# A change to a kernel

A Trainium2 kernel in raw Bass. Each change is traced through the code before it is run; then its result is given, and at the end why.

## The inputs

From the reference program:

~~~python
D_MODEL = 1024
BATCH = 1
SEQ = 256
DEPTH = 2
DEC_BATCH = 1
DEC_SEQ = 64
PAST_LEN = 128
CHUNK = 64
H_A = 4
DK_A = 128
DV_A = 128
CONV_W = 4
H_B = 4
DH_B = 64
BAND_CHUNKS = 8
REL_CLIP = 128
H_C = 4
DK_C = 64
DV_C = 64
ROPE_BASE = 10000.0
D_FF = 2816
EPS = 1e-6
NEG_INF = -1e30
MIX_A = H_A * DV_A
MIX_B = H_B * DH_B
MIX_C = H_C * DV_C
MIX = MIX_A + MIX_B + MIX_C
CONV_DIM = 2 * H_A * DK_A + H_A * DV_A
BAND = BAND_CHUNKS * CHUNK
IN_SIZES = (CONV_DIM, MIX_A, H_A, H_A, MIX_B, MIX_B, MIX_B, H_C * DK_C, H_C * DK_C, MIX_C, MIX_C)
IN_COLS = sum(IN_SIZES)
kernel_name = "hybrid_streaming_encoder_step"
_drawn_inputs = setup_inputs
def setup_inputs(seed: int = 0) -> dict:
    key = jax.random.key(seed)
    ks = jax.random.split(key, 32)
    f32 = jnp.float32
    nrm = lambda k, shape, scale: jax.random.normal(k, shape, f32) * scale
    band_len = min(BAND, PAST_LEN)
    dt = jnp.exp(jax.random.uniform(ks[20], (DEPTH, H_A), f32, math.log(1e-3), math.log(1e-1)))
    return {
        "x_prompt": nrm(ks[0], (BATCH, SEQ, D_MODEL), 1.0),
        "x_sample": nrm(ks[1], (DEC_BATCH, DEC_SEQ, D_MODEL), 1.0),
        "state_gdn": nrm(ks[2], (DEPTH, DEC_BATCH, H_A, DK_A, DV_A), DK_A ** -0.5),
        "state_conv": nrm(ks[3], (DEPTH, DEC_BATCH, CONV_W - 1, CONV_DIM), 1.0),
        "cache_band_k": nrm(ks[4], (DEPTH, DEC_BATCH, band_len, H_B, DH_B), 1.0),
        "cache_band_v": nrm(ks[5], (DEPTH, DEC_BATCH, band_len, H_B, DH_B), 1.0),
        "state_ret": nrm(ks[6], (DEPTH, DEC_BATCH, H_C, DK_C, DV_C), 0.5),
        "norm_ffn1": 1.0 + nrm(ks[7], (DEPTH, D_MODEL), 0.02),
        "w_ffn1_gate": nrm(ks[8], (DEPTH, D_MODEL, D_FF), D_MODEL ** -0.5),
        "w_ffn1_up": nrm(ks[9], (DEPTH, D_MODEL, D_FF), D_MODEL ** -0.5),
        "w_ffn1_down": nrm(ks[10], (DEPTH, D_FF, D_MODEL), D_FF ** -0.5),
        "norm_mix": 1.0 + nrm(ks[11], (DEPTH, D_MODEL), 0.02),
        "w_in": nrm(ks[12], (DEPTH, D_MODEL, IN_COLS), D_MODEL ** -0.5),
        "conv_w": nrm(ks[13], (DEPTH, CONV_W, CONV_DIM), CONV_W ** -0.5),
        "a_log": jnp.log(jax.random.uniform(ks[14], (DEPTH, H_A), f32, 1.0, 16.0)),
        "dt_bias": dt + jnp.log(-jnp.expm1(-dt)),
        "gdn_norm": 1.0 + nrm(ks[15], (DEPTH, DV_A), 0.02),
        "rel_bias": nrm(ks[16], (DEPTH, H_B, 2 * REL_CLIP + 1), 0.1),
        "w_out": nrm(ks[17], (DEPTH, MIX, D_MODEL), MIX ** -0.5),
        "norm_ffn2": 1.0 + nrm(ks[18], (DEPTH, D_MODEL), 0.02),
        "w_ffn2_gate": nrm(ks[19], (DEPTH, D_MODEL, D_FF), D_MODEL ** -0.5),
        "w_ffn2_up": nrm(ks[21], (DEPTH, D_MODEL, D_FF), D_MODEL ** -0.5),
        "w_ffn2_down": nrm(ks[22], (DEPTH, D_FF, D_MODEL), D_FF ** -0.5),
        "norm_final": 1.0 + nrm(ks[23], (D_MODEL,), 0.02),
    }
def setup_inputs(seed=0):
    import zlib
    import numpy as np
    out = dict(_drawn_inputs(seed))
    spreads = {}
    factors = {'norm_ffn1': 3.756,
     'gdn_norm': 22.617,
     'rel_bias': 23.104,
     'norm_ffn2': 5.332,
     'norm_final': 8.48,
     'cache_band_k': 3.996,
     'cache_band_v': 3.036}
    for name, (base, spread) in spreads.items():
        noise = np.random.default_rng([zlib.crc32(name.encode()), seed]).standard_normal(out[name].shape)
        drawn = base * np.exp(spread * noise) if base else spread * noise
        out[name] = jnp.asarray(drawn.astype(out[name].dtype))
    for name, factor in factors.items():
        out[name] = (out[name] * factor).astype(out[name].dtype)
    return out
~~~

## The kernel

This version passes the check below. Parts that the changes do not touch are left out, as marked.

~~~python
from contextlib import ExitStack
import math
import numpy as np
import concourse.bass as bass
from concourse import mybir
F32 = mybir.dt.float32
F32R = mybir.dt.float32r
ACT = mybir.ActivationFunctionType
ALU = mybir.AluOpType
AX_X = mybir.AxisListType.X
P = 128
DEPTH, D_MODEL, D_FF = 2, 1024, 2816
SEQ, DEC = 256, 64
T = SEQ + DEC
PAST = 128
EPS = 1e-6
NEG = -1e30
KD = D_MODEL // P
KF = D_FF // P
NJ = KF // 2
H = 4
CONV_W, CONV_DIM = 4, 1536
CB = CONV_DIM // P
IN_COLS = 3848
TAIL0 = 2048
REL = 257
PAD = CONV_W - 1
UPW = PAD + SEQ + PAD + DEC
CW = UPW - PAD
TILES = [(0, 0, 128), (128, 128, 128), (256, 256 + PAD, 64)]
LN_EXP = "natural_log_exp_and_others"
RAW, SPLIT = 3, 2
SLOT = 2048
DOWN_K = KF // 2
U_FFN = 2 * NJ + 2 * KD
U_FFN1, U_IN, U_OUT, U_FFN2 = 0, U_FFN, U_FFN + 16, U_FFN + 20
UNITS = 2 * U_FFN + 20
assert UNITS % RAW == 0
R_F1, R_MIX, R_F2, R_CONV, R_GDN, R_STATE, R_FINAL = 0, 8, 16, 24, 72, 73, 109
NPAR = 117
G_ROW = {"f1": R_F1, "mix": R_MIX, "f2": R_F2, "fin": R_FINAL}
BUFFERS = ("vb", "kt", "aT", "Vt", "U", "Us", "Vn", "Ysb", "lm")
PAR_LOADS = 6
FIRST_CONSTS = 2 * P + 2
IN_UNITS = [("qb", 0, 2056), ("kb", 0, 2312), ("tail", 0, TAIL0), ("conv", 2, 512), ("conv", 3, 768),
# ... lines 46 to 48 left out
UNIT_OF = {unit[:2]: n for n, unit in enumerate(IN_UNITS)}
TAIL = UNIT_OF["tail", 0]
CONV_SEQ = [i for kind, i, _ in IN_UNITS if kind == "conv"]
CONV_POS = {i: at for at, i in enumerate(CONV_SEQ)}
PARTS = 4
HB, QB = 64, 32
LEVELS = {t: [s for s in (2, 4, 8, 16, 32, 64) if s < L] for t, (_, _, L) in enumerate(TILES)}
def work(text):
    return [tuple(int(x) if x.isdigit() else x for x in word.split(":")) for word in text.split()]
PE_WORK = work("""
part:0:0 part:0:1 stat part:0:2 bkc part:0:3 part:1:0 part:1:1 part:1:2 part:1:3 part:2:0 part:2:1 part:3:0 ba
part:3:1 part:3:2 part:3:3 part:4:0 sB:0 sA:0 part:4:1 part:4:2 part:4:3 part:5:0 dcol part:5:1 ss:4 part:5:2
ss:5 part:5:3 part:6:0 part:6:1 ss:6 D:1 D:0 part:6:2 ss:7 part:6:3 part:7:0 part:7:1 btok:0 part:7:2 pT:0
part:7:3 D:2 part:8:0 sB:1 sA:1 part:8:1 part:8:2 part:8:3 G:2 btok:1 G:1 G:0 part:9:0 part:9:1 ss:0 btok:2
part:9:2 T1:2 T1:0 T1:1 Y:2:2 Y:0:2 oB:0 pT:1 part:9:3 sB:2 Z:0:2 Z:2:2 Y:1:2 ss:1 part:10:0 sA:2 Y:2:4 Y:0:4
Z:1:2 part:10:1 kt:0 part:10:2 oB:1 Z:0:4 Y:1:4 Z:2:4 part:10:3 part:11:0 ss:2 part:11:1 ss:3 pT:2 sA:3 Y:0:8
Z:1:4 sB:3 part:11:2 QK:2 part:11:3 Y:2:8 Y:1:8 Z:0:8 oB:2 QK:0 part:12:0 part:12:1 Z:1:8 Y:0:16 Z:2:8 part:12:2
# ... lines 66 to 72 left out
ACT_WORK = work("""
# ... lines 74 to 82 left out
DVE_WORK = work("""
# ... lines 84 to 94 left out
POOL_WORK = work("""
# ... lines 96 to 98 left out
def ranks(*orders):
    out = {}
    for order in orders:
        seen = {}
        for step in order:
            seen[step[0]] = seen.get(step[0], 0) + 1
            out[step] = seen[step[0]]
    return out
RANK = ranks(PE_WORK, ACT_WORK, DVE_WORK, POOL_WORK)
SPLIT_ORDER = (4, 5, 6, 7, 0, 1, 2, 3)
LO_SLOT = {4: 6, 5: 7, 6: 0, 7: 1, 0: 2, 1: 3, 2: 4, 3: 5}
PER_TILE = ("vt", "D", "G", "QK", "kt", "T1", "Y", "Z", "kS", "vn", "o", "Su", "on", "btok", "ctok", "cqk", "cqx", "oC", "R",
            "eD", "lm", "t1", "y", "as", "ktv", "vtv", "vnv", "osq", "Suv", "rno", "btv", "oCv", "ug",
            "lmx", "U", "W", "z", "aT", "qs", "kSv", "og", "zg", "ctv", "cqv", "cqw", "qd", "Rv")
def small_uses():
    yield ("stat", 0)
    for s in PE_WORK:
        if s == ("stat",):
            yield ("stat", 1)
        elif s[0] not in ("part", "proj"):
            yield s
    yield ("stat", 2)
STORES = 10
USE = {key: (i % 4, i // 4) for i, key in enumerate(small_uses())}
Y_BANKS = (0, 1, 4, 5, 6, 7)
BANK_USES = [sum(k == n for k, _ in USE.values()) for n in range(4)]
def unit_cols(u):
    if u == U_IN + TAIL:
        return KD * P
    return DOWN_K * P if any(u0 + 2 * NJ <= u < u0 + U_FFN for u0 in (U_FFN1, U_FFN2)) else SLOT
PER_LAYER = dict(hh_f1=8, hl_f1=8, sq_f1=0, sum_f1=0, hh_mix=8, hl_mix=8, sq_mix=8, sum_mix=7, hh_f2=8, hl_f2=8, sq_f2=4,
                 sum_f2=4, o_hi_done=8, o_lo_done=8, rstd_done=3, gate_normed=22, gate_silu=22, gate_scaled=22,
                 product=22, act_hi_done=22, act_lo_done=22, x_ffn1=8, x_out=4, x_ffn2=8, hi_half=16, lo_half=16,
                 unit_out=16, pads_zero=1, state_kept=6, tap0_done=6, conv_done=12, last_kept=6, silu_done=6, sq2_done=4,
                 rn_done=8, qk_normed=8, gates_in=1, gates_act=1, gates_done=1, nd_done=1, ed_done=1, spread=3, eD_done=2,
# ... lines 134 to 138 left out
    parts = {}
# ... lines 140 to 163 left out
    for L in (128, 64):
# ... lines 165 to 171 left out
def build(nc, x_prompt, x_sample, state_gdn, state_conv, cache_k, cache_v, state_ret, norm_ffn1, w_g1, w_u1, w_d1,
          norm_mix, w_in, conv_w, a_log, dt_bias, gdn_norm, rel_bias, w_out, norm_ffn2, w_g2, w_u2, w_d2,
          norm_final, consts, y_prompt, y_sample, p_gdn, p_conv, p_k, p_v, p_ret, s_gdn, s_conv, s_k, s_v, s_ret):
    _, CAT = constants()
    ctx = ExitStack()
    with ctx:
        def sb(name, shape, dt=F32):
            return ctx.enter_context(nc.sbuf_tensor(name, shape, dt))
        def sem(name):
            return ctx.enter_context(nc.semaphore(name))
        bias_row = nc.dram_tensor("bias_row", (H, 384), F32, kind="Internal")
        bias_copies = nc.dram_tensor("bias_copies", (P, H, 384), F32, kind="Internal")
        cst = sb("cst", [P, consts.shape[1]])
        xT = sb("xT", [P, KD, T])
        with ExitStack() as late:
            yg = late.enter_context(nc.sbuf_tensor("yg", [P, KD, T], F32))
        hh = sb("hh", [P, KD, T], F32R)
        hl = sb("hl", [P, KD, T], F32R)
        raw = sb("raw", [P, RAW, SLOT])
        whi = sb("whi", [P, SPLIT, SLOT], F32R)
        wlo = sb("wlo", [P, SPLIT, SLOT], F32R)
        tmp = sb("tmp", [P, 8, CW])
        rstd = sb("rstd", [P, T])
        par_all = sb("par_all", [P, DEPTH, NPAR])
# ... lines 196 to 198 left out
        sS = sb("sS", [P, H, P])
        sR = sb("sR", [P, 2, 64])
        ea = sb("ea", [P, H])
        dtb = sb("dtb", [P, H])
        spare = sb("spare", [P, 6])
        rs = sb("rs", [P, 3])
        with ExitStack() as ffn:
            act_hi = ffn.enter_context(nc.sbuf_tensor("act_hi", [P, KF, T], F32R))
            act_lo = ffn.enter_context(nc.sbuf_tensor("act_lo", [P, KF, T], F32R))
            gs = ffn.enter_context(nc.sbuf_tensor("gs", [P, 2, T], F32))
            prod = ffn.enter_context(nc.sbuf_tensor("prod", [P, 2, T], F32))
        with ExitStack() as ends:
            tok = ends.enter_context(nc.sbuf_tensor("tok", [P, 3, D_MODEL], F32))
            parrow = ends.enter_context(nc.sbuf_tensor("parrow", [NPAR, DEPTH, P], F32))
        with ExitStack() as shared:
            up = shared.enter_context(nc.sbuf_tensor("up", [P, 4, UPW], F32))
        with ExitStack() as shared:
            z = shared.enter_context(nc.sbuf_tensor("z", [P, 4, T], F32))
        sb("up_rest", [P, 4 * UPW])
        with ExitStack() as mixed:
            mixed.enter_context(nc.sbuf_tensor("q_rows", [P, 4 * CW + 8], F32))
            o_hi = mixed.enter_context(nc.sbuf_tensor("o_hi", [P, KD, T], F32R))
        qkv = sb("qkv", [P, CB, CW])
        with ExitStack() as mixed:
            o_lo = mixed.enter_context(nc.sbuf_tensor("o_lo", [P, KD, T], F32R))
# ... lines 224 to 232 left out
        GX, AX, RX, G, NDR, ND, ED = 0, 2, 4, 6, 7, 8, 9
        rn = sb("rn", [P, 2, CW])
        edl = sb("edl", [P, 3, H])
        def square(buf, at=0, n=P):
            return buf.rearrange("p h l -> p (h l)")[:, at:at + H * n].rearrange("p (h l) -> p h l", h=H)
        B = []
        for t in range(2):
            made = dict(vb0=vb0, kt0=kt0)
            if t == 1:
                with ExitStack() as third:
                    whi3 = third.enter_context(nc.sbuf_tensor("whi_third", [P, SLOT], F32R))
# ... lines 244 to 251 left out
        def third_lo(k):
            first, _, rows = LO3[k >= 5]
            return rows[:, (k - first) * 2 * P:(k - first + 1) * 2 * P]
        B[0].update(lm=square(early), Ysb=square(early, H * P, DEC))
        eD = [None, B[1]["Us"], square(early, H * P + H * DEC, DEC)]
        def both(Vn, L):
            v = square(Vn, 0, DEC).rearrange("p h l -> p (h l)").rearrange("p (a h l) -> p a h l", a=2, h=H)
            return v[0:L, 0], v[0:L, 1]
        def joined(Vn):
            return square(Vn, H * DEC, DEC)[0:HB]
        def quarters(L):
            return [slice(QB * c, QB * c + QB) for c in range(L // QB)]
# ... lines 264 to 272 left out
        btv = sb("btv", [P, 3, 256])
        kcT = ck[:, :].rearrange("p (b t) -> p b t", b=2)
        ctk, ctv = ck, cv
        aC = pT[:, :].rearrange("p (h l) -> p h l", h=H)
        oC = prob[:, :].rearrange("p (b l) -> p b l", b=2)
        rsc = sb("rsc", [P, 2, T])
        baT = rsc[0:8, 0, :]
        psum = ctx.enter_context(nc.psum_tensor("psum", [P, 8, 512], F32))
        def C(name, rows=P, cols=None):
            at, n = CAT[name]
            return cst[0:rows, at:at + (cols or n)]
        landed = [sem(f"landed{i}") for i in range(RAW)]
        hi_done = sem("hi_done")
        lo_done = sem("lo_done")
        unit_used = sem("unit_used")
# ... lines 288 to 302 left out
        def marks_of(layer):
            def S(name, n):
                return marks[name], layer * PER_LAYER[name] + n
            return S
        STEP = {n: sem(n) for n in ("act_step", "dve_step", "pool_step")}
        filled = [sem(f"filled{i}") for i in range(4)]
        drained = [sem(f"drained{i}") for i in range(4)]
        END = {n: sem(n) for n in ("hh_fin", "sq_fin", "sum_fin", "y_turned", "token_stat", "rs_done", "y_act", "y_dve",
# ... lines 311 to 316 left out
        def small(key):
            return psum[:, 4 + USE[key][0], :]
        def banks_of(layer):
            def use(key):
                k, n = USE[key]
                return k, layer * BANK_USES[k] + n
            def open_bank(pe, key):
                k, n = use(key)
                if n:
                    pe.wait_ge(drained[k], n)
            def fill(ins, key):
                ins.then_inc(filled[USE[key][0]], 1)
            def wait_filled(eng, key):
                k, n = use(key)
                eng.wait_ge(filled[k], n + 1)
            def wait_drained(eng, key):
                k, n = use(key)
                eng.wait_ge(drained[k], n + 1)
            return open_bank, fill, wait_filled, wait_drained
        class Engine:
            def __init__(self, eng, step):
                self.eng, self.step, self.done = eng, STEP[step], 0
                self.layer, self.counts = 0, {}
            def next_layer(self):
                assert all(n == (self.layer + 1) * PER_LAYER[name] for name, n in self.counts.items()), self.counts
                self.layer += 1
                return self
            def do(self, ins, name=None):
                if name is None:
                    self.done += 1
                    ins.then_inc(self.step, 1)
                    self.eng.wait_ge(self.step, self.done)
                    return
                self.counts[name] = self.counts.get(name, 0) + 1
                ins.then_inc(marks[name], 1)
                self.eng.wait_ge(marks[name], self.counts[name])
            def drain(self, ins, key):
                k, n = USE[key]
                ins.then_inc(drained[k], 1)
                self.eng.wait_ge(drained[k], self.layer * BANK_USES[k] + n + 1)
        def in_turn(eng, first, blocks, last, body):
            for n in range(first):
                body(n, 0)
            assert (blocks - first - last) % 2 == 0
            if blocks - first - last:
                with eng.Fori(0, (blocks - first - last) // 2) as i:
                    body(first, i)
                    body(first + 1, i)
            for n in range(blocks - last, blocks):
                body(n, 0)
        def pairs_of(L):
            return [(slice(HB * a, HB * a + QB), slice(HB * a + QB, HB * a + HB)) for a in range(L // HB)]
        def convs_done(i):
            return max(RANK["conv", i, c] for c in range(2))
        def column(layer, at):
            return par_all[:, layer, at:at + 1]
        def rows_of(n):
            return rstd[:, None, :].to_broadcast([P, n, T])
        block = ctx.enter_context(nc.Block())
        @block.sync
        def _(sp):
            def load(layer, u, src):
                sp.wait_ge(lo_done, layer * UNITS + u + 1)
                n = src.shape[1] * src.shape[2]
                dst = raw[:, u % RAW, 0:n].rearrange("p (k c) -> p k c", k=src.shape[1])
                sp.dma_start(dst, src).then_inc(landed[u % RAW], 16)
            def view(w, layer, row0, rows, col, cols):
                return w[layer, row0:row0 + rows, col:col + cols].rearrange("(k p) c -> p k c", p=P)
            def ffn_units(layer, u0, wg, wu, wd):
                for j in range(NJ):
                    load(layer, u0 + 2 * j, view(wg, layer, 0, D_MODEL, j * 256, 256))
                    load(layer, u0 + 2 * j + 1, view(wu, layer, 0, D_MODEL, j * 256, 256))
                for b in range(KD):
                    for r in range(2):
                        load(layer, u0 + 2 * NJ + 2 * b + r, view(wd, layer, r * DOWN_K * P, DOWN_K * P, b * P, P))
            for t in range(2):
                sp.dma_start(tok[:, t, :], x_prompt[0, t * P:(t + 1) * P, :]).then_inc(x_loaded, 16)
            sp.dma_start(tok[0:DEC, 2, :], x_sample[0]).then_inc(x_loaded, 16)
            for layer in range(DEPTH):
                ffn_units(layer, U_FFN1, w_g1, w_u1, w_d1)
                for n, (kind, _, col) in enumerate(IN_UNITS):
                    load(layer, U_IN + n, view(w_in, layer, 0, D_MODEL, col, P if kind == "tail" else 256))
                for d in range(4):
                    load(layer, U_OUT + d, view(w_out, layer, 0, D_MODEL, d * 256, 256))
                ffn_units(layer, U_FFN2, w_g2, w_u2, w_d2)
            for t, (_, _, L) in enumerate(TILES):
                r0 = 64 if t == 2 else 0
                for half, done in ((0, "y_act"), (1, "y_dve")):
                    sp.wait_ge(END[done], t + 1)
                    cols = slice(half * 512, half * 512 + 512)
                    dst = y_sample[0, :, cols] if t == 2 else y_prompt[0, t * P:(t + 1) * P, cols]
                    sp.dma_start(dst, tok[r0:r0 + L, t, cols]).then_inc(END["y_stored"], 16)
            sp.wait_ge(END["y_stored"], 6 * 16)
        @block.gpsimd
        def _(pool):
            pool.memset(spare[:, 3:4], 0.0).then_inc(lo_done, RAW)
            pool.wait_ge(lo_done, RAW)
            pool.memset(spare[:, 4:5], 0.0).then_inc(unit_used, SPLIT)
            pool.wait_ge(unit_used, SPLIT)
            pool.memset(rs[:, :], 1.0).then_inc(token_rs, 1)
            pool.wait_ge(token_rs, 1)
            def idle(n):
                return pool.tensor_tensor(spare[:, n:n + 1], C("eps"), C("eps"), ALU.add)
            def add_squares(me, S, src, dst, last):
                for k in range(1, last + 1):
                    pool.wait_ge(*S(src, k + 1))
                    me.do(pool.tensor_tensor(tmp[:, 0, 0:T], tmp[:, 0, 0:T], tmp[:, k, 0:T], ALU.add), dst)
            pool.wait_ge(ident_loaded, 16)
# ... lines 425 to 428 left out
            for layer in range(DEPTH):
                S = marks_of(layer)
# ... lines 431 to 439 left out
                for w, dst in ((a_log, ea), (dt_bias, dtb)):
                    pool.dma_start(dst[:, :], w[one].to_broadcast([P, H])).then_inc(gate_loaded, 16)
                pool.dma_start(sS[:, :, :], state_gdn[one].rearrange("a e h k v -> k (a e h) v")
                               ).then_inc(state_loaded, 16)
# ... lines 444 to 468 left out
                stores = 0
                def store(dst, src):
                    nonlocal stores
                    pool.dma_start(dst, src).then_inc(stored, 16)
                    stores += 16
                for step in POOL_WORK:
# ... lines 475 to 483 left out
                    elif kind == "last":
                        pool.wait_ge(*S("unit_out", RANK["out", UNIT_OF["conv", t]]))
                        slot = 2 * (CONV_POS[t] % 2)
                        for s, end in enumerate((PAD + SEQ, UPW)):
                            me.do(pool.tensor_copy(lastc[:, s, :, 2 * t:2 * t + 2].rearrange("p r b -> p b r"),
                                                   up[:, slot:slot + 2, end - PAD:end]), "last_kept" if s else None)
                    elif kind == "ug":
                        L = TILES[t][2]
# ... lines 492 to 543 left out
        def _(pe):
# ... lines 545 to 559 left out
            def third_products(layer):
                pe.wait_ge(lo_done, layer * UNITS + U_OUT + 2 + 1 + RAW)
                for k in range(KD):
                    for b in range(2):
                        out = psum[:, 2 + b, 0:T]
                        wh = whi3[:, (2 * k + b) * P:(2 * k + b + 1) * P]
                        wl = third_lo(k)[:, b * P:(b + 1) * P]
                        pe.matmul(out, wh, o_hi[:, k, :], start=k == 0, stop=False)
                        pe.matmul(out, wh, o_lo[:, LO_SLOT[k], :], start=False, stop=False)
                        mm = pe.matmul(out, wl, o_hi[:, k, :], start=False, stop=k == KD - 1)
                mm.then_inc(unit_used, 1)
            def token_statistics():
                pe.wait_ge(par_loaded, PAR_LOADS * 16)
                pe.wait_ge(x_in, KD)
                for m in range(DEPTH):
                    mm = turn(psum[:, 6 + m, 0:NPAR], parrow[:, m, :])
                mm.then_inc(par_turned, 1)
                key = ("stat", 0)
                for t, (c0, _, L) in enumerate(TILES):
                    pe.wait_ge(spread_rs, t + 1)
                    mm = pe.matmul(small(key)[:, c0:c0 + L], C("ones", L), tmp[0:L, t, 0:L], start=True, stop=True)
                fill(mm, key)
            def statistics(i, summed, n):
                key = ("stat", i)
                open_bank(pe, key)
                pe.wait_ge(*S(summed, n))
                fill(pe.matmul(small(key)[:, 0:T], C("ones"), tmp[:, 0, 0:T], start=True, stop=True), key)
            def ffn_products(layer, u0, f, ready, stat):
                x_done = "x_ffn2" if f else "x_ffn1"
                last = f == 1 and layer == DEPTH - 1
# ... lines 590 to 604 left out
                def act_ready(k0):
                    return lambda k: pe.wait_ge(*S("act_lo_done", NJ * f + (k0 + k) // 2 + 1))
                def down(n, i):
                    u = u0 + 2 * NJ + 2 * n
                    if n == 0:
                        pe.wait_ge(*S("gate_normed", NJ * f + NJ))
                    if n >= 2:
                        pe.wait_ge(*S(x_done, 2 * i + n - 1))
                    products(layer, u, i, DOWN_K, 1, act_hi, act_lo, (2 * f + n % 2,), stop=False,
                             before=None if n else act_ready(0))
                    products(layer, u + 1, i, DOWN_K, 1, act_hi, act_lo, (2 * f + n % 2,), k0=DOWN_K, start=False,
                             before=None if n else act_ready(DOWN_K))
                    if last and n:
                        turn_out(n - 1)
                in_turn(pe, 1, NJ, 0, gate_up)
                in_turn(pe, KD if last else 2, KD, 0 if last else 2, down)
            def turn_out(k):
                pe.wait_ge(END["hh_fin"], k + 1)
                for t, c0 in enumerate((0, P, T - P)):
                    mm = turn(psum[:, Y_BANKS[2 * t + k // 4], (k % 4) * P:(k % 4 + 1) * P], yg[:, k, c0:c0 + P])
                mm.then_inc(END["y_turned"], 1)
            keys_normed = max(RANK["nk", h] for h in range(H, 2 * H))
            def heads(key, L, width, lhs, rhs):
                bank = small(key)
                for h in range(H):
                    mm = pe.matmul(bank[0:L, h * width:(h + 1) * width], lhs(h), rhs(h), start=True, stop=True)
                fill(mm, key)
            def turn(out, src):
                n = src.shape[0]
                return pe.transpose(out, src, C("ident", n, n))
            pe.wait_ge(ident_loaded, 16)
            pe.wait_ge(x_loaded, 64)
            turn(psum[:, 7, 0:KD], parrow[R_F1:R_F1 + KD, 0, :]).then_inc(par_turned, 1)
            for k in range(KD):
                if k == 7:
# ... lines 640 to 643 left out
            for layer in range(DEPTH):
                S = marks_of(layer)
# ... lines 646 to 648 left out
                def first_ready(k):
                    pe.wait_ge(*S("hl_f1", k + 1))
                    if layer == 0:
                        pe.wait_ge(*((first_lo, k + 1) if k < KD - 1 else (lo_done, 1 + RAW)))
                ffn_products(layer, U_FFN1, 0, first_ready, (0, "sum_f1", KD - 1))
                pe.wait_ge(consts_loaded, 16)
                for step in PE_WORK:
                    kind, t = step[0], (step[1] if len(step) > 1 else None)
                    if kind == "part":
                        part, s = step[2], (U_IN + t) % SPLIT
                        nb = 1 if t == TAIL else 2
                        parts = PARTS * nb // 2
                        ks = KD // parts
                        if part == 0 and t >= 2:
                            pe.wait_ge(*S("unit_out", RANK["out", t - 2]))
                        if t and (part == parts // 2 or t == TAIL):
                            pe.wait_ge(lo_done, layer * UNITS + U_IN + t + 1 + RAW)
                        elif t and part == 0:
                            pe.wait_ge(*S("lo_half", t - (t >= TAIL)))
                        for k in range(part * ks, part * ks + ks):
                            if t == 0:
                                pe.wait_ge(*S("hl_mix", k + 1))
                                if k == 0:
                                    pe.wait_ge(lo_done, layer * UNITS + U_IN + 1 + RAW)
                            for b in range(nb):
                                out = psum[:, 2 - 2 * (t % 2) + b, 0:T]
                                at = (k * nb + b) * P
                                wh, wl = whi[:, s, at:at + P], wlo[:, s, at:at + P]
                                pe.matmul(out, wh, hh[:, k, :], start=k == 0, stop=False)
                                pe.matmul(out, wh, hl[:, k, :], start=False, stop=False)
                                mm = pe.matmul(out, wl, hh[:, k, :], start=False, stop=k == KD - 1)
                        if part == parts - 1:
                            mm.then_inc(unit_used, 1)
                        continue
                    if kind == "proj":
                        at = step[2]
                        if at == 0:
                            pe.wait_ge(lo_done, layer * UNITS + U_OUT + t + 1 + RAW)
                            pe.wait_ge(*S("unit_out", RANK["out", 14 + t]))
                        pe.wait_ge(*S("o_lo_done", at + 1))
                        k, s = SPLIT_ORDER[at], (U_OUT + t) % SPLIT
# ... lines 690 to 696 left out
                        if at == KD - 1:
                            mm.then_inc(unit_used, 1)
                        continue
                    if kind == "stat":
# ... lines 701 to 712 left out
                        state, rstate = (pS, pR) if t < 2 else (sS, sR)
                    if kind in ("sA", "sB", "pT", "oB"):
                        b, r = t // 2, slice(64 * (t % 2), 64 * (t % 2) + 64)
                    if kind == "ba":
                        pe.wait_ge(*S("unit_out", RANK["out", TAIL]))
                        for n, (c0, _, L) in enumerate(TILES):
                            mm = turn(bank[0:L, 8 * n:8 * n + 8], baT[:, c0:c0 + L])
                        fill(mm, step)
                    elif kind == "ss":
                        pe.wait_ge(*S("sq2_done", RANK["sq", t // 2]))
                        fill(pe.matmul(bank[:, 0:CW], C("ones"), tmp[:, (t + 4) % 8, :], start=True, stop=True), step)
                    elif kind == "dcol":
                        pe.wait_ge(*S("gates_done", 1))
# ... lines 726 to 876 left out
                    elif kind == "ctok":
                        pe.wait_ge(*S("rope_done", RANK["rotv", 1]))
                        pe.wait_ge(*S("unit_out", RANK["out", UNIT_OF["vc", 0]]))
                        for b in range(2):
                            turn(bank[0:L, b * P:(b + 1) * P], bk[:, b, c0:c0 + L])
# ... lines 882 to 944 left out
        def _(act):
            A = act.activation
            def split_hi(layer, u):
                if u == UNITS:
                    layer, u = layer + 1, 0
                if layer == DEPTH:
                    return
                n = unit_cols(u)
                act.wait_ge(landed[u % RAW], (layer * (UNITS // RAW) + u // RAW + 1) * 16)
                act.wait_ge(unit_used, layer * UNITS + u + 1)
                ins = A(whi[:, u % SPLIT, 0:n], raw[:, u % RAW, 0:n], ACT.Copy)
                ins.then_inc(hi_done, 1)
                act.wait_ge(hi_done, layer * UNITS + u + 1)
            def split_hi_half(layer, u, c, me):
                act.wait_ge(landed[u % RAW], (layer * (UNITS // RAW) + u // RAW + 1) * 16)
                act.wait_ge(unit_used, layer * UNITS + u + 1)
                cols = slice(c * SLOT // 2, (c + 1) * SLOT // 2)
                ins = A(whi[:, u % SPLIT, cols], raw[:, u % RAW, cols], ACT.Copy)
                if c == 0 and u != U_IN + TAIL:
                    me.do(ins, "hi_half")
                else:
                    ins.then_inc(hi_done, 1)
                    act.wait_ge(hi_done, layer * UNITS + u + 1)
            def rsqrt(dst, src, scale, me, key, name, extra=0.0):
                me.drain(A(dst, src, ACT.Ln, bias=C("eps"), scale=scale), key)
                me.do(A(dst, dst, ACT.Exp, bias=extra, scale=-0.5), name)
            def scaled_hi(layer, norm, k, dst, ins_done):
                ins_done(A(dst[:, k, :], xT[:, k, :], ACT.Copy, scale=column(layer, G_ROW[norm] + k)))
            def squares(k, n, ins_done):
                ins_done(A(tmp[:, k:k + n, 0:T], xT[:, k:k + n, :], ACT.Square))
            def marked(me, name):
                return lambda ins: me.do(ins, name)
            def ended(name, value):
                def ins_done(ins):
                    ins.then_inc(END[name], 1)
                    act.wait_ge(END[name], value)
                return ins_done
            def statistics(i, me):
                key = ("stat", i)
                wait_filled(act, key)
                rsqrt(rstd[:, :], small(key)[:, 0:T], 1.0 / D_MODEL, me, key, "rstd_done")
            def ffn(layer, u0, f, stat, norm, me):
                def act_hi_of(n):
                    act.wait_ge(*S("product", NJ * f + n + 1))
                    me.do(A(act_hi[:, 2 * n:2 * n + 2, :], prod[:, :, :], ACT.Copy), "act_hi_done")
                def next_input(n):
                    act.wait_ge(*S("x_ffn2" if f else "x_ffn1", n + 1))
                    if norm == "fin":
                        scaled_hi(layer, norm, n, yg, ended("hh_fin", n + 1))
                        squares(n, 1, ended("sq_fin", n + 1))
                    else:
                        scaled_hi(layer + (norm == "f1"), norm, n, hh, marked(me, "hh_" + norm))
                        squares(n, 1, marked(me, "sq_" + norm))
# ... lines 998 to 1035 left out
            act.wait_ge(x_loaded, 64)
            act.wait_ge(unit_used, SPLIT)
            act.wait_ge(token_rs, 1)
            quarters_of = lambda x: x.rearrange("p (a b) -> p a b", a=4)
            def token_squares(t, L):
                A(tmp[0:L, 4:8, 0:256], quarters_of(tok[0:L, t, :]), ACT.Square, accum_out=rs[0:L, t:t + 1]
                  ).then_inc(token_rs, 1)
                act.wait_ge(token_rs, t + 2)
            token_squares(0, P)
            act.wait_ge(par_turned, 2)
            for k in range(KD):
# ... lines 1047 to 1050 left out
                done, count = (first_hi, k + 1) if k < KD - 1 else (hi_done, 1)
                A(whi[:, 0, k * 256:k * 256 + 256], raw[:, 0, k * 256:k * 256 + 256], ACT.Copy).then_inc(done, 1)
                act.wait_ge(done, count)
                if k in (2, 5):
                    token_squares(k // 2, TILES[k // 2][2])
            A(rs[:, :], rs[:, :], ACT.Ln, bias=C("eps"), scale=1.0 / D_MODEL).then_inc(token_rs, 1)
            act.wait_ge(token_rs, 5)
            A(rs[:, :], rs[:, :], ACT.Exp, scale=-0.5).then_inc(token_rs, 1)
            act.wait_ge(token_rs, 6)
            for layer in range(DEPTH):
                S = marks_of(layer)
# ... lines 1062 to 1067 left out
                for step in ACT_WORK:
# ... lines 1069 to 1242 left out
                    elif kind == "zs":
                        act.wait_ge(*S("unit_out", max(RANK["out", UNIT_OF["z", n]] for n in range(2))))
                        me.do(A(z[:, :, :], z[:, :, :], ACT.Silu), "z_done")
                    elif kind == "gs":
                        act.wait_ge(*S("unit_out", RANK["out", UNIT_OF["gc", 0]]))
                        me.do(A(gc[:, :, :], gc[:, :, :], ACT.Silu), "gc_done")
                    elif kind == "oCv":
# ... lines 1250 to 1279 left out
                def next_rows(d):
                    act.wait_ge(*S("x_out", d + 1))
                    for k in (2 * d, 2 * d + 1):
                        scaled_hi(layer, "f2", k, hh, marked(me, "hh_f2"))
                    squares(2 * d, 2, marked(me, "sq_f2"))
# ... lines 1285 to 1292 left out
            act.wait_ge(END["token_stat"], 1)
            A(rs[:, :], psum[:, 2, 0:3], ACT.Ln, bias=C("eps"), scale=1.0 / D_MODEL).then_inc(END["rs_done"], 1)
            act.wait_ge(END["rs_done"], 1)
            A(rs[:, :], rs[:, :], ACT.Exp, scale=-0.5).then_inc(END["rs_done"], 1)
            act.wait_ge(END["rs_done"], 2)
            act.wait_ge(END["y_turned"], KD)
            for t in range(3):
                r = slice(64, P) if t == 2 else slice(0, P)
                A(tok[r, t, 0:512], psum[r, Y_BANKS[2 * t], :], ACT.Copy, scale=rs[r, t:t + 1]).then_inc(END["y_act"], 1)
        @block.vector
        def _(dve):
            V = dve
            def split_lo(layer, u):
                if u == UNITS:
                    layer, u = layer + 1, 0
                if layer == DEPTH:
                    return
                n, s = unit_cols(u), u % SPLIT
                dve.wait_ge(hi_done, layer * UNITS + u + 1)
                V.tensor_tensor(wlo[:, s, 0:n], raw[:, u % RAW, 0:n], whi[:, s, 0:n].bitcast(F32),
                                ALU.subtract).then_inc(lo_done, 1)
                dve.wait_ge(lo_done, layer * UNITS + u + 1 + RAW)
            def split_lo_half(layer, u, c, me):
                cols = slice(c * SLOT // 2, (c + 1) * SLOT // 2)
                s = u % SPLIT
                half = c == 0 and u != U_IN + TAIL
                if half:
                    dve.wait_ge(*marks_of(layer)("hi_half", u - U_IN - (u >= U_IN + TAIL)))
                else:
                    dve.wait_ge(hi_done, layer * UNITS + u + 1)
                ins = V.tensor_tensor(wlo[:, s, cols], raw[:, u % RAW, cols], whi[:, s, cols].bitcast(F32), ALU.subtract)
                if half:
                    me.do(ins, "lo_half")
                else:
                    ins.then_inc(lo_done, 1)
                    dve.wait_ge(lo_done, layer * UNITS + u + 1 + RAW)
            def wait_products(layer, u):
                dve.wait_ge(unit_used, layer * UNITS + u + 1 + SPLIT)
            def scaled_lo(layer, norm, k, me):
                dve.wait_ge(*marks_of(layer)("hh_" + norm, k + 1))
                me.do(V.scalar_tensor_tensor(hl[:, k, :], xT[:, k, :], column(layer, G_ROW[norm] + k),
                                             hh[:, k, :].bitcast(F32), ALU.mult, ALU.subtract), "hl_" + norm)
            def ffn(layer, u0, f, norm, me):
                def product_of(n):
                    wait_products(layer, u0 + 2 * n + 1)
                    me.do(V.tensor_tensor(prod[:, :, :], gs[:, :, :], psum[:, 2 - 2 * f:4 - 2 * f, 0:T], ALU.mult), "product")
                def act_lo_of(n):
                    dve.wait_ge(*S("act_hi_done", NJ * f + n + 1))
                    me.do(V.tensor_tensor(act_lo[:, 2 * n:2 * n + 2, :], prod[:, :, :],
                                          act_hi[:, 2 * n:2 * n + 2, :].bitcast(F32), ALU.subtract), "act_lo_done")
                def update(n):
                    wait_products(layer, u0 + 2 * NJ + 2 * n + 1)
                    me.do(V.scalar_tensor_tensor(xT[:, n, :], psum[:, 2 * f + n % 2, 0:T], 0.5, xT[:, n, :], ALU.mult, ALU.add),
                          "x_ffn2" if f else "x_ffn1")
                def next_lo(n):
                    if norm != "fin":
                        scaled_lo(layer + (norm == "f1"), norm, n, me)
# ... lines 1350 to 1380 left out
            def first_lo_part(k):
                done, value = (first_hi, k + 1) if k < KD - 1 else (hi_done, 1)
                dve.wait_ge(done, value)
                part = slice(k * 256, k * 256 + 256)
                done, value = (first_lo, k + 1) if k < KD - 1 else (lo_done, 1 + RAW)
                V.tensor_tensor(wlo[:, 0, part], raw[:, 0, part], whi[:, 0, part].bitcast(F32), ALU.subtract).then_inc(done, 1)
                dve.wait_ge(done, value)
            def copy_x(k):
                dve.wait_ge(x_turned, k + 1)
                V.tensor_copy(xT[:, k, :], psum[:, k, 0:T]).then_inc(x_in, 1)
                dve.wait_ge(x_in, k + 1)
            dve.wait_ge(par_turned, 1)
            V.tensor_copy(par_all[:, 0, 0:KD], psum[:, 7, 0:KD]).then_inc(par_turned, 1)
            dve.wait_ge(par_turned, 2)
            for k in range(KD):
# ... lines 1396 to 1400 left out
            for layer in range(DEPTH):
                S = marks_of(layer)
# ... lines 1403 to 1412 left out
                for step in DVE_WORK:
# ... lines 1414 to 1423 left out
                    elif kind == "lx":
                        u = U_OUT + 2
                        dve.wait_ge(hi_done, layer * UNITS + u + 1)
                        wait_products(layer, U_IN + 15)
                        for k0, k1, rows in LO3:
                            cols = slice(k0 * 2 * P, k1 * 2 * P)
                            ins = V.tensor_tensor(rows[:, 0:(k1 - k0) * 2 * P], raw[:, u % RAW, cols],
                                                  whi3[:, cols].bitcast(F32), ALU.subtract)
                            if k1 == KD:
                                ins.then_inc(lo_done, 1)
                                dve.wait_ge(lo_done, layer * UNITS + u + 1 + RAW)
                            else:
                                me.do(ins)
                    elif kind == "out":
                        wait_products(layer, U_IN + t)
                        if t == 0:
                            dve.wait_ge(*S("rstd_done", 2))
# ... lines 1441 to 1445 left out
                                dve.wait_ge(*S("last_kept", RANK["last", CONV_SEQ[CONV_POS[i] - 2]]))
                            me.do(V.tensor_tensor(up[:, slot:slot + 2, PAD:PAD + SEQ], src[:, :, 0:SEQ],
                                                  rows_of(2)[:, :, 0:SEQ], ALU.mult))
                            me.do(V.tensor_tensor(up[:, slot:slot + 2, PAD + SEQ + PAD:UPW], src[:, :, SEQ:T],
                                                  rows_of(2)[:, :, SEQ:T], ALU.mult), "unit_out")
                        elif what == "tail":
                            me.do(V.tensor_tensor(baT[:, :], src[0:8, 0, :], rstd[0:8, :], ALU.mult), "unit_out")
                        else:
                            if what == "z":
                                dve.wait_ge(*S("last_kept", 6))
                                dst = z[:, 2 * i:2 * i + 2, :]
                            else:
                                dst = dict(qb=bq, kb=bk, vb=bv, qc=bq, kc=bk, vc=bv, gc=gc)[what][:, :, :]
# ... lines 1459 to 1465 left out
                            me.do(V.tensor_tensor(dst, src, rows_of(2), ALU.mult), "unit_out")
# ... lines 1467 to 1525 left out
                        me.do(V.tensor_tensor(Wt, Wt, blocks("block_ident", slice(0, L)), ALU.add), "tri_done")
# ... lines 1527 to 1670 left out
                def residual(d):
                    wait_products(layer, U_OUT + d)
                    x = xT[:, 2 * d:2 * d + 2, :]
                    me.do(V.tensor_tensor(x, psum[:, 2 - 2 * (d % 2):4 - 2 * (d % 2), 0:T], x, ALU.add), "x_out")
                def next_rows(d):
                    for k in (2 * d, 2 * d + 1):
                        scaled_lo(layer, "f2", k, me)
# ... lines 1678 to 1693 left out
_INS = ["x_prompt", "x_sample", "state_gdn", "state_conv", "cache_band_k", "cache_band_v", "state_ret", "norm_ffn1",
        "w_ffn1_gate", "w_ffn1_up", "w_ffn1_down", "norm_mix", "w_in", "conv_w", "a_log", "dt_bias", "gdn_norm",
        "rel_bias", "w_out", "norm_ffn2", "w_ffn2_gate", "w_ffn2_up", "w_ffn2_down", "norm_final"]
_OUTS = [(1, SEQ, D_MODEL), (1, DEC, D_MODEL),
# ... lines 1698 to 1701 left out
def kernel(**inputs):
# ... lines 1703 to 1709 left out
    for name, a in arrays.items():
        args.append(nc.dram_tensor(name, a.shape, mybir.dt.from_np(a.dtype), kind="ExternalInput").ap())
    for i, shape in enumerate(_OUTS):
        args.append(nc.dram_tensor(f"out_{i}", shape, F32, kind="ExternalOutput").ap())
# ... lines 1714 to 1717 left out
~~~

## The check

Each version is built for the chip and then run in the instruction-level simulator with its race detector on. The run must end, and the outputs must be finite and agree with the reference within bounds. A version can fail by a data race, a semaphore race, a deadlock, NaN or inf, wrong values, a read of memory that it has not written, or a refusal by the build. The simulator fills memory that was never written with NaN and refuses most reads of bytes that still belong to an earlier tile. The race detector takes semaphore waits and drains, with what follows from them, as order. Queue order serves between TensorE's matmuls and transposes, except in the row-tile case below; on another engine it does not order a compute instruction's write after an earlier compute instruction's read, whatever the distance. It also counts as data races, when nothing orders them, two engines on one PSUM bank and 32-partition quadrant, reads included; two matmuls from different row tiles of one tiling mode into one bank and quadrant; and two Pool instructions in which different Q7 cores both read or both write the same 16 partitions, the cores being counted from each operand's start partition. A wait on an engine's compute instruction covers its earlier compute instructions. Most reads of SBUF or PSUM bytes last written under another tensor's name are refused, padding included.

## Change 1, to the kernel above

~~~diff
--- before.py
+++ after.py
@@ -56,7 +56,7 @@
 def work(text):
     return [tuple(int(x) if x.isdigit() else x for x in word.split(":")) for word in text.split()]
 PE_WORK = work("""
-part:0:0 part:0:1 stat part:0:2 bkc part:0:3 part:1:0 part:1:1 part:1:2 part:1:3 part:2:0 part:2:1 part:3:0 ba
+part:0:0 part:0:1 stat part:0:2 bkc part:0:3 part:1:0 part:1:1 part:1:2 part:1:3 tail part:3:0 ba
 part:3:1 part:3:2 part:3:3 part:4:0 sB:0 sA:0 part:4:1 part:4:2 part:4:3 part:5:0 dcol part:5:1 ss:4 part:5:2
 ss:5 part:5:3 part:6:0 part:6:1 ss:6 D:1 D:0 part:6:2 ss:7 part:6:3 part:7:0 part:7:1 btok:0 part:7:2 pT:0
 part:7:3 D:2 part:8:0 sB:1 sA:1 part:8:1 part:8:2 part:8:3 G:2 btok:1 G:1 G:0 part:9:0 part:9:1 ss:0 btok:2
@@ -115,7 +115,7 @@
     for s in PE_WORK:
         if s == ("stat",):
             yield ("stat", 1)
-        elif s[0] not in ("part", "proj"):
+        elif s[0] not in ("part", "proj", "tail"):
             yield s
     yield ("stat", 2)
 STORES = 10
@@ -124,7 +124,7 @@
 BANK_USES = [sum(k == n for k, _ in USE.values()) for n in range(4)]
 def unit_cols(u):
     if u == U_IN + TAIL:
-        return KD * P
+        return KD * QB
     return DOWN_K * P if any(u0 + 2 * NJ <= u < u0 + U_FFN for u0 in (U_FFN1, U_FFN2)) else SLOT
 PER_LAYER = dict(hh_f1=8, hl_f1=8, sq_f1=0, sum_f1=0, hh_mix=8, hl_mix=8, sq_mix=8, sum_mix=7, hh_f2=8, hl_f2=8, sq_f2=4,
                  sum_f2=4, o_hi_done=8, o_lo_done=8, rstd_done=3, gate_normed=22, gate_silu=22, gate_scaled=22,
@@ -202,6 +202,7 @@
         dtb = sb("dtb", [P, H])
         spare = sb("spare", [P, 6])
         rs = sb("rs", [P, 3])
+        wt = sb("wt", [P, KD, QB])
         with ExitStack() as ffn:
             act_hi = ffn.enter_context(nc.sbuf_tensor("act_hi", [P, KF, T], F32R))
             act_lo = ffn.enter_context(nc.sbuf_tensor("act_lo", [P, KF, T], F32R))
@@ -276,7 +277,7 @@
         aC = pT[:, :].rearrange("p (h l) -> p h l", h=H)
         oC = prob[:, :].rearrange("p (b l) -> p b l", b=2)
         rsc = sb("rsc", [P, 2, T])
-        baT = rsc[0:8, 0, :]
+        baT = rsc[:, 0, :]
         psum = ctx.enter_context(nc.psum_tensor("psum", [P, 8, 512], F32))
         def C(name, rows=P, cols=None):
             at, n = CAT[name]
@@ -395,7 +396,7 @@
             for layer in range(DEPTH):
                 ffn_units(layer, U_FFN1, w_g1, w_u1, w_d1)
                 for n, (kind, _, col) in enumerate(IN_UNITS):
-                    load(layer, U_IN + n, view(w_in, layer, 0, D_MODEL, col, P if kind == "tail" else 256))
+                    load(layer, U_IN + n, view(w_in, layer, 0, D_MODEL, col, QB if kind == "tail" else 256))
                 for d in range(4):
                     load(layer, U_OUT + d, view(w_out, layer, 0, D_MODEL, d * 256, 256))
                 ffn_units(layer, U_FFN2, w_g2, w_u2, w_d2)
@@ -656,12 +657,10 @@
                     kind, t = step[0], (step[1] if len(step) > 1 else None)
                     if kind == "part":
                         part, s = step[2], (U_IN + t) % SPLIT
-                        nb = 1 if t == TAIL else 2
-                        parts = PARTS * nb // 2
-                        ks = KD // parts
+                        nb, parts, ks = 2, PARTS, KD // PARTS
                         if part == 0 and t >= 2:
                             pe.wait_ge(*S("unit_out", RANK["out", t - 2]))
-                        if t and (part == parts // 2 or t == TAIL):
+                        if t and part == parts // 2:
                             pe.wait_ge(lo_done, layer * UNITS + U_IN + t + 1 + RAW)
                         elif t and part == 0:
                             pe.wait_ge(*S("lo_half", t - (t >= TAIL)))
@@ -679,6 +678,14 @@
                                 mm = pe.matmul(out, wl, hh[:, k, :], start=False, stop=k == KD - 1)
                         if part == parts - 1:
                             mm.then_inc(unit_used, 1)
+                        continue
+                    if kind == "tail":
+                        pe.wait_ge(*S("unit_out", RANK["out", TAIL - 2]))
+                        pe.wait_ge(lo_done, layer * UNITS + U_IN + TAIL + 1 + RAW)
+                        for k in range(KD):
+                            r = slice(QB * (k % 4), QB * (k % 4) + QB)
+                            mm = pe.matmul(psum[r, 2 - 2 * (TAIL % 2), 0:T], wt[:, k, :], xT[:, k, :], start=k < 4, stop=k >= 4)
+                        mm.then_inc(unit_used, 1)
                         continue
                     if kind == "proj":
                         at = step[2]
@@ -716,7 +723,8 @@
                     if kind == "ba":
                         pe.wait_ge(*S("unit_out", RANK["out", TAIL]))
                         for n, (c0, _, L) in enumerate(TILES):
-                            mm = turn(bank[0:L, 8 * n:8 * n + 8], baT[:, c0:c0 + L])
+                            mm = pe.matmul(bank[0:L, 8 * n:8 * n + 8], baT[:, c0:c0 + L], C("block_ident")[:, 0:8],
+                                           start=True, stop=True)
                         fill(mm, step)
                     elif kind == "ss":
                         pe.wait_ge(*S("sq2_done", RANK["sq", t // 2]))
@@ -959,7 +967,10 @@
                 act.wait_ge(landed[u % RAW], (layer * (UNITS // RAW) + u // RAW + 1) * 16)
                 act.wait_ge(unit_used, layer * UNITS + u + 1)
                 cols = slice(c * SLOT // 2, (c + 1) * SLOT // 2)
-                ins = A(whi[:, u % SPLIT, cols], raw[:, u % RAW, cols], ACT.Copy)
+                if u == U_IN + TAIL:
+                    ins = A(wt[:, :, :].rearrange("p k c -> p (k c)"), raw[:, u % RAW, 0:unit_cols(u)], ACT.Copy)
+                else:
+                    ins = A(whi[:, u % SPLIT, cols], raw[:, u % RAW, cols], ACT.Copy)
                 if c == 0 and u != U_IN + TAIL:
                     me.do(ins, "hi_half")
                 else:
@@ -1320,7 +1331,11 @@
                     dve.wait_ge(*marks_of(layer)("hi_half", u - U_IN - (u >= U_IN + TAIL)))
                 else:
                     dve.wait_ge(hi_done, layer * UNITS + u + 1)
-                ins = V.tensor_tensor(wlo[:, s, cols], raw[:, u % RAW, cols], whi[:, s, cols].bitcast(F32), ALU.subtract)
+                if u == U_IN + TAIL:
+                    gains = par_all[:, layer, R_MIX:R_MIX + KD][:, :, None].to_broadcast([P, KD, QB])
+                    ins = V.tensor_tensor(wt[:, :, :], wt[:, :, :], gains, ALU.mult)
+                else:
+                    ins = V.tensor_tensor(wlo[:, s, cols], raw[:, u % RAW, cols], whi[:, s, cols].bitcast(F32), ALU.subtract)
                 if half:
                     me.do(ins, "lo_half")
                 else:
@@ -1449,7 +1464,7 @@
                             me.do(V.tensor_tensor(up[:, slot:slot + 2, PAD + SEQ + PAD:UPW], src[:, :, SEQ:T],
                                                   rows_of(2)[:, :, SEQ:T], ALU.mult), "unit_out")
                         elif what == "tail":
-                            me.do(V.tensor_tensor(baT[:, :], src[0:8, 0, :], rstd[0:8, :], ALU.mult), "unit_out")
+                            me.do(V.tensor_tensor(baT[:, :], src[:, 0, :], rstd[:, :], ALU.mult), "unit_out")
                         else:
                             if what == "z":
                                 dve.wait_ge(*S("last_kept", 6))
~~~

### Trace

1. The hunks in order.
- `PE_WORK`: `part:2:0 part:2:1` become `tail`. `small_uses` skips `tail`.
- `unit_cols`: the tail unit goes from 1024 to 256 columns.
- New `wt` is [P, 8, 32] F32, 1024 bytes per partition.
- `baT` widens from 8 rows of `rsc` to 128.
- The SP load takes 32 columns.
- The `part` branch loses its tail cases. A `tail` branch multiplies `wt` by `xT` into four quadrants of one bank.
- `ba` becomes a matmul with `block_ident`.
- `split_hi_half` and `split_lo_half` write `wt` for the tail.
- The `out` step for the tail takes 128 rows.

2. Numbers. U_FFN = 22 + 16 = 38, so U_IN = 38, U_OUT = 54, UNITS = 96. TAIL = 2, so u = 40, with raw slot 40 % 3 = 1. The bank is 2 - 2*(2%2) = 2, as in the old `part` code with b = 0.

3. Does the load match its readers? The source is w_in columns 2048 to 2079 of 3848, in bounds. `n = 8*32 = 256`, and the destination is viewed as (k c) with c = 32. ACT reads `raw[:, 1, 0:256]`, and `wt` flattened is also 256 with c = 32. The counts agree, and every byte of `wt` is written before the multiply.

4. Are the marks kept? ACT's condition `c == 0 and u != U_IN + TAIL` still sends the tail to `hi_done`. The DVE branch still raises `lo_done` once. The `lo_half` waits run t = 1 → 1, t = 3 → 2, t = 15 → 14, so unit 2 has no half mark, as before. The number of half calls for the tail sits in left-out work lists, but one `hi_done` per unit fits a single call with c = 0, which formerly covered 1024 columns exactly.

5. Is `wt` ordered? ACT writes it and increments `hi_done`. DVE waits `layer*UNITS + 41`, scales in place, and increments `lo_done`. PE waits `lo_done >= layer*96 + 38 + 2 + 1 + 3`, which is 44 in layer 0: three initial counts plus units 0 to 40. In layer 1 ACT rewrites `wt` after `unit_used >= 96 + 41 = 137`. With two initial counts that means 135 units used, far past layer 0's tail as unit number 41. The reuse is closed.

6. Can raw slot 1 be overwritten too soon? Unit 43 loads after `lo_done >= 44`, the tail's own increment. DVE reached that increment after `hi_done`, so ACT's read is finished even though DVE no longer reads raw itself.

7. Is `whi`/`wlo` slot 0 disturbed? The tail no longer writes it. Unit 42 still waits `unit_used >= 43`, which includes the tail's increment after unit 38. Removing accesses adds no conflict.

8. Does `xT` hold the right rows when `tail` reads it? Unit 0's products waited for `hl_mix` 1 to 8, and each `scaled_lo` follows the DVE update of that `xT` row. The next printed writer is `residual(d)`, behind `wait_products(layer, U_OUT + d)`, which is past the tail. Both ends are ordered.

9. PSUM groups. Trips k = 0, 1, 2, 3 use partitions 0, 32, 64 and 96 with start; k = 4 to 7 return to the same quadrants with stop. Could one start clear another quadrant's bits? The Trainium skill's PSUM page says the zero region is the bank times the quadrants written, so a 32-column output clears only its own. Each quadrant gets exactly k plus k+4. All eight contractions use 128 rows, so row tiles do not differ. Output starts at 0/32/64/96 are legal column tiles, and N = 320 fits a bank.

10. Bank ordering. Before `tail`, PE waits `unit_out` for `("out", 0)`, the old condition with t - 2 = 0. DVE reads bank 2 after unit 40's products; `unit_used` is on the eighth matmul and its wait covers the earlier ones. `part:4:0` still waits for `("out", 2)`, and `part:3` writes banks 0 and 1.

11. Arithmetic. Previously the tail multiplied weights by the gained, split input. Now `wt[p,k,c]` is multiplied by `par_all[p, layer, R_MIX + k]` and contracted with ungained `xT`. The gain belongs to input row k*128 + p, so this is equal. `rstd` is per token and is applied in `out`. Operands are F32, so no low part is needed. The broadcast gives [128, 8, 32] on both inputs of one legal SBUF `tensor_tensor`.

12. What is in `baT`? Row 32q + j holds column j for k = q and q + 4. All 128 rows of bank 2 are written by the four column tiles, `rstd` covers all partitions through the 128-column ones matmul, and `baT` is written in full under `rsc`. The extra columns j = 8 to 31 are real w_in columns and finite.

13. `ba` yields out[l, j] = sum over p of baT[p, l] * block_ident[p, j]. It needs ones at p % 32 == j for j < 8. The definition in `constants` is left out. The name, the 32-row `quarters`, and its addition to `Wt` through `blocks("block_ident", ...)` suit stacked 32 by 32 identities. A 64 period would lose two quadrants. No printed line shows such a period, so this stays a risk and not a finding.

14. The `ba` operands: K = 128, M = L, N = 8, fp32. Starts at columns 0, 8 and 16 share a bank, but no group accumulates across them, so cleared bits lose no data. `consts_loaded` is awaited before the PE loop, and `fill` still follows the last matmul.

15. Does widening `rsc` collide with another user? Rows 0 to 7 were already written here and read by `ba`. A user of whole `rsc` rows must already be ordered with them. The remaining `rsc` users are left out, and no printed line touches only rows 8 and up.

16. Space grows by 1024 bytes. The total cannot be formed from the printed allocations. `wt` lies before the overlay stacks, so it aliases none of them and shifts later ones equally.

17. `RANK` gains only the key `("tail",)`, and bank uses are unchanged by the exclusion in `small_uses`. No deadlock follows.

18. Forecast: the orders and the algebra hold, so a pass is expected. The riskiest new access is the four-quadrant accumulation in bank 2, closed by `start=k < 4` with per-quadrant clearing and by the `unit_used` increment on the last matmul. The leftover doubt is the unseen period of `block_ident`, which would give wrong values.

Verdict before the run: it passes the check (chance of passing: 77 in 100).

### Result

The version passed the check.

## Why change 1 passed

A near version deadlocked:

~~~text
DeadlockException: Deadlock detected!
simulate(): machine quiescent with 12 timeline(s) still parked — deadlock:
  Core 0: PE waits for ACT, ACT waits for PE.
  The program has branches, so an instruction said to be still to come may never run.
  Core 0: PE is stuck at I-1996 (EventSemaphore, just before kernel.py:735): drained3 (Sem192) is 0 and must be >= 1. ACT I-8977 (Activation, kernel.py:1247) would add 1, but comes 32 instructions after I-8919, where ACT is stuck; 57 more instructions would add to it.
[cut]
~~~

From that version to this one:

~~~diff
--- before.py
+++ after.py
@@ -116,5 +116,5 @@
         if s == ("stat",):
             yield ("stat", 1)
-        elif s[0] not in ("part", "proj"):
+        elif s[0] not in ("part", "proj", "tail"):
             yield s
     yield ("stat", 2)
~~~

The new `tail` step writes bank 2, one of the product banks, and takes no small bank. `small_uses` must therefore skip it, and `elif s[0] not in ("part", "proj", "tail"):` does so.

`USE` deals keys round four banks as `(i % 4, i // 4)`. In the near version the order is ("stat", 0), ("stat", 1), `bkc`, `tail`, so `tail` becomes use 0 of bank 3. The printed `tail` branch ends in `continue` and never fills that use, and no engine drains it. `ba`, `sB:0`, `sA:0` and `dcol` follow, which makes `dcol` use 1 of bank 3. `open_bank` then waits for `drained[3]` to reach 1. The message shows exactly this: `drained3` is 0 and must be at least 1. The waiting step is likely `dcol`. The increments named are later ACT work, and ACT itself waits for PE.

With `tail` excluded, `ba` is use 0 of bank 3 and `dcol` is use 1 of bank 2, as in the kernel before the change.

The arithmetic holds too. Four quadrants each accumulate k and k+4, each `start` clears only its own quadrant by the Trainium skill's PSUM page, and `ba` sums the quadrants. The definition of `block_ident` is left out; the passing values support its 32-row period.

On a chip. No chip run of this version is shown, and a pass in the simulator leaves that open.

The trace in hindsight. Step 17 holds the deciding point, in one clause: excluding `tail` in `small_uses` leaves the bank uses unchanged. Steps 9 to 12 rightly close the accumulation, the bank order and the algebra.

Step 16 is false in "`wt` lies before the overlay stacks, so it aliases none of them". The `late` stack with `yg` stands before `wt`. There is still no alias, because `yg` takes 8 * 320 * 4 = 10240 bytes and `hh`, allocated over it, takes the same 10240.

Step 13 rested on a guess about `block_ident`, and step 15 on unseen users of `rsc`. The result settles both doubts for the simulator, and the space total for the build.

To carry over. When a new step joins a work list from which bank turns are counted, check that it either fills and gets drained in its turn or is excluded from the count. A turn nobody drains stalls the next user of that bank.
